# Expert weights loaded in partition-major row order, with token rows and hidden activations permuted to match

A Trainium2 kernel in raw Bass, reviewed for correctness before it was run.

## The reference

~~~python
import jax, jax.numpy as jnp
from jax import lax
import numpy as np
D_MODEL = 1024
BATCH = 1
SEQ = 256
DEPTH = 2
CTX_LEN = 256
GRID_W = 64
EPS = 1e-6
NA_HEADS = 8
NA_HEAD_DIM = 64
NA_WIDTH = NA_HEADS * NA_HEAD_DIM
NA_WIN_ROWS = 8
NA_WIN_COLS = 16
ROPE_THETA = 10000.0
ROT_HALF = NA_HEAD_DIM // 2
HG_HEADS = 4
HG_KEY_DIM = 128
HG_VAL_DIM = 128
HG_KEY_WIDTH = HG_HEADS * HG_KEY_DIM
HG_VAL_WIDTH = HG_HEADS * HG_VAL_DIM
HG_CHUNK = 64
GATE_FLOOR = 1e-30
IN_WIDTH = 3 * NA_WIDTH + 3 * HG_KEY_WIDTH + 2 * HG_VAL_WIDTH + 2 * D_MODEL
N_EXPERTS = 16
N_GROUPS = 4
EXPERTS_PER_GROUP = N_EXPERTS // N_GROUPS
TOP_K = 2
EXPERT_FF = 512
MASK_VALUE = -1e9
kernel_name = "hybrid_na_hgrn2_grouped_moe_dit"
def rms_norm(x, g):
    xf = x.astype(jnp.float32)
    y = xf * lax.rsqrt(jnp.mean(xf * xf, axis=-1, keepdims=True) + EPS)
    return (y * g.astype(jnp.float32)).astype(x.dtype)
def modulate(h, shift, scale):
    return h * (1 + scale) + shift
def to_heads(t, n):
    B, L, _ = t.shape
    return t.reshape(B, L, n, -1).transpose(0, 2, 1, 3)
def from_heads(t):
    B, H, L, d = t.shape
    return t.transpose(0, 2, 1, 3).reshape(B, L, H * d)
def split_columns(p):
    widths = (NA_WIDTH,) * 3 + (HG_KEY_WIDTH,) * 3 + (HG_VAL_WIDTH,) * 2 + (D_MODEL,) * 2
    offs = np.cumsum(widths)[:-1].tolist()
    return jnp.split(p, offs, axis=-1)
def axial_rope(L):
    t = jnp.arange(L, dtype=jnp.int32)
    row = (t // GRID_W).astype(jnp.float32)
    col = (t % GRID_W).astype(jnp.float32)
    inv = ROPE_THETA ** (-jnp.arange(0, ROT_HALF, 2, dtype=jnp.float32) / ROT_HALF)
    ang = jnp.concatenate([row[:, None] * inv, col[:, None] * inv], axis=-1)
    return jnp.cos(ang), jnp.sin(ang)
def apply_rope(x, cos, sin):
    xp = x.astype(jnp.float32).reshape(*x.shape[:-1], NA_HEAD_DIM // 2, 2)
    x1, x2 = xp[..., 0], xp[..., 1]
    out = jnp.stack([x1 * cos - x2 * sin, x1 * sin + x2 * cos], axis=-1)
    return out.reshape(x.shape).astype(x.dtype)
def na_indices(rows):
    wr = min(NA_WIN_ROWS, rows)
    L = rows * GRID_W
    t = jnp.arange(L, dtype=jnp.int32)
    r, col = t // GRID_W, t % GRID_W
    rs = jnp.clip(r - wr // 2, 0, rows - wr)
    cs = jnp.clip(col - NA_WIN_COLS // 2, 0, GRID_W - NA_WIN_COLS)
    kr = rs[:, None, None] + jnp.arange(wr, dtype=jnp.int32)[None, :, None]
    kc = cs[:, None, None] + jnp.arange(NA_WIN_COLS, dtype=jnp.int32)[None, None, :]
    full = (L, wr, NA_WIN_COLS)
    shape = (rows, GRID_W, wr * NA_WIN_COLS)
    idx = jnp.broadcast_to(kr * GRID_W + kc, full).reshape(shape)
    dr = jnp.broadcast_to(kr - r[:, None, None] + NA_WIN_ROWS - 1, full).reshape(shape)
    dc = jnp.broadcast_to(kc - col[:, None, None] + NA_WIN_COLS - 1, full).reshape(shape)
    return idx, dr, dc
def neighbourhood_attention(q_l, k_l, v_l, k_c, v_c, rel_bias, rows):
    B, H, L, dh = q_l.shape
    idx, dr, dc = na_indices(rows)
    scale = dh ** -0.5
    q_blocks = jnp.moveaxis(q_l.reshape(B, H, rows, GRID_W, dh), 2, 0)
    def block(args):
        q_b, idx_b, dr_b, dc_b = args
        k_g = k_l[:, :, idx_b]
        v_g = v_l[:, :, idx_b]
        s_win = jnp.einsum('bhqd,bhqkd->bhqk', q_b, k_g).astype(jnp.float32) * scale \
            + rel_bias[:, dr_b, dc_b].astype(jnp.float32)[None]
        s_ctx = jnp.einsum('bhqd,bhkd->bhqk', q_b, k_c).astype(jnp.float32) * scale
        p = jax.nn.softmax(jnp.concatenate([s_win, s_ctx], axis=-1), axis=-1).astype(v_l.dtype)
        nk = idx_b.shape[-1]
        return jnp.einsum('bhqk,bhqkd->bhqd', p[..., :nk], v_g) + jnp.einsum('bhqk,bhkd->bhqd', p[..., nk:], v_c)
    o = lax.map(block, (q_blocks, idx, dr, dc))
    return jnp.moveaxis(o, 0, 2).reshape(B, H, L, dh)
def context_attention(q_c, k_c, v_c):
    s = jnp.einsum('bhqd,bhkd->bhqk', q_c, k_c).astype(jnp.float32) * (q_c.shape[-1] ** -0.5)
    p = jax.nn.softmax(s, axis=-1).astype(v_c.dtype)
    return jnp.einsum('bhqk,bhkd->bhqd', p, v_c)
def layer_lower_bounds(raw):
    p = jax.nn.softmax(raw.astype(jnp.float32), axis=0)
    return jnp.cumsum(p, axis=0) - p[0:1]
def hgrn2_gates(f, lb):
    lb = lb.astype(jnp.float32).reshape(HG_HEADS, 1, HG_KEY_DIM)
    f = f.astype(jnp.float32)
    g = lb + (1 - lb) * jax.nn.sigmoid(f)
    log_g = jnp.log(jnp.maximum(g, GATE_FLOOR))
    k = (1 - lb) * jax.nn.sigmoid(-f)
    return k, log_g
def gla_chunked(q, k, v, log_g, s0):
    B, H, L, dk = q.shape
    n = L // HG_CHUNK
    out_dtype = v.dtype
    def chunks(t):
        return jnp.moveaxis(t.astype(jnp.float32).reshape(B, H, n, HG_CHUNK, t.shape[-1]), 2, 0)
    incl = jnp.tril(jnp.ones((HG_CHUNK, HG_CHUNK), dtype=bool))[..., None]
    def step(S, xs):
        qc, kc, vc, gc = xs
        b = jnp.cumsum(gc, axis=2)
        diff = b[:, :, :, None, :] - b[:, :, None, :, :]
        decay = jnp.where(incl, jnp.exp(jnp.where(incl, diff, 0.0)), 0.0)
        A = jnp.einsum('bhtsk,bhsk->bhts', decay * qc[:, :, :, None, :], kc)
        o = jnp.einsum('bhts,bhsv->bhtv', A, vc) + jnp.einsum('bhtk,bhkv->bhtv', qc * jnp.exp(b), S)
        b_last = b[:, :, -1:, :]
        S_new = jnp.exp(b_last[:, :, 0, :])[..., None] * S \
            + jnp.einsum('bhsk,bhsv->bhkv', kc * jnp.exp(b_last - b), vc)
        return S_new, o
    s_fin, o = lax.scan(step, s0, (chunks(q), chunks(k), chunks(v), chunks(log_g)))
    o = jnp.moveaxis(o, 0, 2).reshape(B, H, L, v.shape[-1])
    return o.astype(out_dtype), s_fin
def hgrn2_bidirectional(q_l, i_l, q_c, i_c, dirs):
    B = q_l.shape[0]
    o_lat, o_ctx = [], []
    for f_l, f_c, lb, flip in dirs:
        rev = (lambda t: t[:, :, ::-1]) if flip else (lambda t: t)
        k_c, lg_c = hgrn2_gates(f_c, lb)
        k_l, lg_l = hgrn2_gates(f_l, lb)
        s0 = jnp.zeros((B, HG_HEADS, HG_KEY_DIM, HG_VAL_DIM), jnp.float32)
        oc, s_ctx = gla_chunked(rev(q_c), rev(k_c), rev(i_c), rev(lg_c), s0)
        ol, _ = gla_chunked(rev(q_l), rev(k_l), rev(i_l), rev(lg_l), s_ctx)
        o_lat.append(rev(ol))
        o_ctx.append(rev(oc))
    return o_lat[0] + o_lat[1], o_ctx[0] + o_ctx[1]
def gated_head_norm(o, gate, gain):
    return from_heads(rms_norm(o, gain)) * jax.nn.silu(gate)
def merge_branches(o_na, o_hg, hg_gate, gate_na, gate_hg, hg_gain, w_na_o, w_hg_o, w_out):
    y_na = from_heads(o_na) @ w_na_o
    y_hg = gated_head_norm(o_hg, hg_gate, hg_gain) @ w_hg_o
    return (jax.nn.sigmoid(gate_na) * y_na + jax.nn.sigmoid(gate_hg) * y_hg) @ w_out
def parallel_mixer(h_lat, h_ctx, w_in, rel_bias, lb_f, lb_b, hg_gain, w_na_o, w_hg_o, w_out, with_ctx_out):
    B, L, _ = h_lat.shape
    rows = L // GRID_W
    (na_q_l, na_k_l, na_v_l, hq_l, hf_l, hb_l, hi_l, hg_l, ga_l, gh_l) = split_columns(h_lat @ w_in)
    (na_q_c, na_k_c, na_v_c, hq_c, hf_c, hb_c, hi_c, hg_c, ga_c, gh_c) = split_columns(h_ctx @ w_in)
    cos, sin = axial_rope(L)
    q_l = apply_rope(to_heads(na_q_l, NA_HEADS), cos, sin)
    k_l = apply_rope(to_heads(na_k_l, NA_HEADS), cos, sin)
    v_l = to_heads(na_v_l, NA_HEADS)
    k_c = to_heads(na_k_c, NA_HEADS)
    v_c = to_heads(na_v_c, NA_HEADS)
    o_na_l = neighbourhood_attention(q_l, k_l, v_l, k_c, v_c, rel_bias, rows)
    dirs = ((to_heads(hf_l, HG_HEADS), to_heads(hf_c, HG_HEADS), lb_f, False),
            (to_heads(hb_l, HG_HEADS), to_heads(hb_c, HG_HEADS), lb_b, True))
    o_hg_l, o_hg_c = hgrn2_bidirectional(to_heads(jax.nn.silu(hq_l), HG_HEADS), to_heads(hi_l, HG_HEADS),
                                         to_heads(jax.nn.silu(hq_c), HG_HEADS), to_heads(hi_c, HG_HEADS), dirs)
    y_l = merge_branches(o_na_l, o_hg_l, hg_l, ga_l, gh_l, hg_gain, w_na_o, w_hg_o, w_out)
    if not with_ctx_out:
        return y_l, None
    o_na_c = context_attention(to_heads(na_q_c, NA_HEADS), k_c, v_c)
    y_c = merge_branches(o_na_c, o_hg_c, hg_c, ga_c, gh_c, hg_gain, w_na_o, w_hg_o, w_out)
    return y_l, y_c
def grouped_moe(h, w_router, router_bias, w_gate, w_up, w_down):
    shp = h.shape
    t = h.reshape(-1, shp[-1])
    scores = jax.nn.sigmoid((t @ w_router).astype(jnp.float32))
    grouped = (scores + router_bias.astype(jnp.float32)).reshape(-1, N_GROUPS, EXPERTS_PER_GROUP)
    group_score = lax.top_k(grouped, TOP_K)[0].sum(-1)
    g_sel = jnp.argmax(group_score, axis=-1)
    in_group = (jnp.arange(N_GROUPS) == g_sel[:, None])[..., None]
    cand = jnp.where(in_group, grouped, MASK_VALUE).reshape(-1, N_EXPERTS)
    _, e_idx = lax.top_k(cand, TOP_K)
    w = jnp.take_along_axis(scores, e_idx, axis=-1)
    w = w / jnp.sum(w, axis=-1, keepdims=True)
    combine = jnp.sum(jax.nn.one_hot(e_idx, N_EXPERTS, dtype=jnp.float32) * w[..., None], axis=1).astype(t.dtype)
    out = jnp.zeros_like(t)
    for e in range(N_EXPERTS):
        h_e = jax.nn.silu(t @ w_gate[e]) * (t @ w_up[e])
        out = out + combine[:, e:e + 1] * (h_e @ w_down[e])
    return out.reshape(shp)
def setup_inputs(seed: int = 0) -> dict:
    key = jax.random.key(seed)
    ks = jax.random.split(key, 24)
    D = D_MODEL
    def nrm(k, shape, scale):
        return jax.random.normal(k, shape, jnp.float32) * scale
    return {
        'x': nrm(ks[0], (BATCH, SEQ, D), 1.0),
        'c': nrm(ks[1], (BATCH, D), 1.0),
        'ctx': nrm(ks[2], (BATCH, CTX_LEN, D), 1.0),
        'c_ctx': nrm(ks[3], (D,), 1.0),
        'w_ada': nrm(ks[4], (DEPTH, D, 6 * D), 0.5 * D ** -0.5),
        'b_ada': nrm(ks[5], (DEPTH, 6 * D), 0.02),
        'norm1_g': 1.0 + nrm(ks[6], (DEPTH, D), 0.02),
        'w_in': nrm(ks[7], (DEPTH, D, IN_WIDTH), D ** -0.5),
        'na_rel_bias': nrm(ks[8], (DEPTH, NA_HEADS, 2 * NA_WIN_ROWS - 1, 2 * NA_WIN_COLS - 1), 0.1),
        'hg_lower_fwd': nrm(ks[9], (DEPTH, HG_KEY_WIDTH), 0.1),
        'hg_lower_bwd': nrm(ks[10], (DEPTH, HG_KEY_WIDTH), 0.1),
        'hg_norm_g': 1.0 + nrm(ks[11], (DEPTH, HG_VAL_DIM), 0.02),
        'w_na_o': nrm(ks[12], (DEPTH, NA_WIDTH, D), NA_WIDTH ** -0.5),
        'w_hg_o': nrm(ks[13], (DEPTH, HG_VAL_WIDTH, D), HG_VAL_WIDTH ** -0.5),
        'w_out': nrm(ks[14], (DEPTH, D, D), D ** -0.5),
        'norm2_g': 1.0 + nrm(ks[15], (DEPTH, D), 0.02),
        'w_router': nrm(ks[16], (D, N_EXPERTS), D ** -0.5),
        'router_bias': nrm(ks[17], (N_EXPERTS,), 0.01),
        'w_gate': nrm(ks[18], (DEPTH, N_EXPERTS, D, EXPERT_FF), D ** -0.5),
        'w_up': nrm(ks[19], (DEPTH, N_EXPERTS, D, EXPERT_FF), D ** -0.5),
        'w_down': nrm(ks[20], (DEPTH, N_EXPERTS, EXPERT_FF, D), EXPERT_FF ** -0.5),
        'final_g': 1.0 + nrm(ks[21], (D,), 0.02),
    }
def reference(x, c, ctx, c_ctx, w_ada, b_ada, norm1_g, w_in, na_rel_bias, hg_lower_fwd, hg_lower_bwd,
              hg_norm_g, w_na_o, w_hg_o, w_out, norm2_g, w_router, router_bias, w_gate, w_up, w_down, final_g):
    n_ctx = ctx.shape[1]
    lb_f = layer_lower_bounds(hg_lower_fwd)
    lb_b = layer_lower_bounds(hg_lower_bwd)
    for l in range(DEPTH):
        last = l == DEPTH - 1
        sh1, sc1, g1, sh2, sc2, g2 = [m[:, None, :] for m in jnp.split(jax.nn.silu(c) @ w_ada[l] + b_ada[l], 6, axis=-1)]
        csh1, csc1, cg1, csh2, csc2, cg2 = jnp.split(jax.nn.silu(c_ctx) @ w_ada[l] + b_ada[l], 6, axis=-1)
        h_lat = modulate(rms_norm(x, norm1_g[l]), sh1, sc1)
        h_ctx = modulate(rms_norm(ctx, norm1_g[l]), csh1, csc1)
        y_lat, y_ctx = parallel_mixer(h_lat, h_ctx, w_in[l], na_rel_bias[l], lb_f[l], lb_b[l], hg_norm_g[l],
                                      w_na_o[l], w_hg_o[l], w_out[l], with_ctx_out=not last)
        x = x + g1 * y_lat
        h2_lat = modulate(rms_norm(x, norm2_g[l]), sh2, sc2)
        if last:
            x = x + g2 * grouped_moe(h2_lat, w_router, router_bias, w_gate[l], w_up[l], w_down[l])
        else:
            ctx = ctx + cg1 * y_ctx
            h2_ctx = modulate(rms_norm(ctx, norm2_g[l]), csh2, csc2)
            f = grouped_moe(jnp.concatenate([h2_ctx, h2_lat], axis=1), w_router, router_bias,
                            w_gate[l], w_up[l], w_down[l])
            ctx = ctx + cg2 * f[:, :n_ctx]
            x = x + g2 * f[:, n_ctx:]
    return rms_norm(x, final_g)
_drawn_inputs = setup_inputs
def setup_inputs(seed=0):
    import zlib
    import numpy as np
    out = dict(_drawn_inputs(seed))
    spreads = {}
    factors = {'norm1_g': 3.862,
     'na_rel_bias': 6.673,
     'hg_lower_fwd': 5.843,
     'hg_lower_bwd': 8.0,
     'hg_norm_g': 4.19,
     'final_g': 7.61,
     'norm2_g': 3.032}
    for name, (base, spread) in spreads.items():
        noise = np.random.default_rng([zlib.crc32(name.encode()), seed]).standard_normal(out[name].shape)
        drawn = base * np.exp(spread * noise) if base else spread * noise
        out[name] = __import__('jax').numpy.asarray(drawn.astype(out[name].dtype))
    for name, factor in factors.items():
        out[name] = (out[name] * factor).astype(out[name].dtype)
    return out
~~~

## The kernel before

This version passed the check below.

Parts that the change does not touch are left out, as marked.

~~~python
import numpy as np
import concourse.bass as bass
from concourse import mybir
from contextlib import ExitStack
D = 1024
SEG = 256
TOK = 2 * SEG
DEPTH = 2
P = 128
KT = D // P
GRID_W = 64
WIN_COLS = 16
NA_HEADS = 8
NA_DIM = 64
HG_HEADS = 4
EPS = 1e-6
N_EXPERTS = 16
N_GROUPS = 4
PER_GROUP = N_EXPERTS // N_GROUPS
FF = 512
SLOTS = 4
SLOT = 4096
LEVELS = 7
GATE_FLOOR = 1e-30
MASKED = -1e30
CAPACITY = 128
VEC_BADA = 0
VEC_N1 = VEC_BADA + DEPTH * 48
VEC_N2 = VEC_N1 + DEPTH * KT
VEC_FINAL = VEC_N2 + DEPTH * KT
VEC_LOWER = VEC_FINAL + KT
VEC_HGAIN = VEC_LOWER + 2 * DEPTH * HG_HEADS
VEC_COND = VEC_HGAIN + DEPTH
VEC_RBIAS = VEC_COND + 2 * KT
VEC_GIDX = VEC_RBIAS + N_EXPERTS
VEC_N = VEC_GIDX + 4
C_IDENT, C_ONES, C_ROT, C_COS, C_SIN, C_WMUL, C_WNEG, C_IOTA, C_BEFORE = 0, 128, 256, 384, 640, 896, 960, 1024, 1152
C_N = 1280
def build(nc, A, out, stop=99):
    f32, f32r, u8, i32 = mybir.dt.float32, mybir.dt.float32r, mybir.dt.uint8, mybir.dt.int32
    ALU, ACT, AX = mybir.AluOpType, mybir.ActivationFunctionType, mybir.AxisListType
    V, S, G, T = nc.vector, nc.scalar, nc.gpsimd, nc.tensor
# ... lines 43 to 59 left out
    ADA_GROUPS = ((0, 4), (4, 6), (6, 10), (10, 14), (14, 16), (16, 20), (20, 24))
    COND_AT = 6
# ... lines 62 to 94 left out
    KB = 1024
# ... lines 96 to 104 left out
    UNITS = 10
    SPARE_LANE = 3
# ... lines 107 to 112 left out
    END = C0 + 16 * KB
# ... lines 114 to 185 left out
    GATE, UP, DOWN = range(3)
    LANE = ((5, 1), (0, 3), (2, 4))
    LANES = SLOTS + 2
# ... lines 189 to 215 left out
    token_table = nc.dram_tensor("token_table", (TOK, D), f32, kind="Internal").ap()
    expert_table = nc.dram_tensor("expert_table", (N_EXPERTS * P, D), f32, kind="Internal").ap()
# ... lines 218 to 234 left out
    with ExitStack() as ctx:
        sem = {n: ctx.enter_context(nc.semaphore(n)) for n in names}
        slot_full = [ctx.enter_context(nc.semaphore(f"slot_full{i}")) for i in range(LANES)]
        bank = [ctx.enter_context(nc.psum_tensor(f"bank{i}", [P, 512], f32)) for i in range(8)]
# ... lines 239 to 310 left out
        signalled_by = ({
# ... lines 312 to 319 left out
            "dve": ("group_picked", "group_weighted", "hidden_ready", "upper_kept", "group_spread", "late_rows", "x_joined"),
            "act": ("gated", "cols_kept", "hidden_kept", "lower_kept", "early_rows"),
            "pool": ()})
        spent_by = ((("gate_done", 1), ("up_done", 1), ("y_done", 2)),
# ... lines 324 to 326 left out
        def total(ph, i, name, e, k):
            per = signals[name]
            static = sum(worth(p, name) for p in range(max(1, ph // 2 * 2), ph)) + 4 * per + per * e + k
            return sem[name], (static if i is None else i * (4 * per) + static)
        def by_fours(engine, ph, body):
            count = phases[ph][1]
# ... lines 333 to 351 left out
        PAIRED = 12
# ... lines 353 to 365 left out
        def ends_group(n):
            return n is not None and n + 1 == ada_group(n)[2]
        def beside_pair(l, p):
            if l == 0:
# ... lines 370 to 373 left out
        pairs_before = (0, len(pairs_of(0)))
        def rows(hp, all_segs):
            return slice(4 * hp, 4 * hp + 4) if all_segs else slice(4 * hp + 1, 4 * hp + 4, 2)
        def slot_low(key):
            return ring_lo[:, lane[slot_of(key)], :]
# ... lines 379 to 401 left out
            return [(0, 3), (0, 6), (0, 2), (0, 7), (1, 6)].index((l, s)) * KT + k + 1
        chunks_before, tiles_before = (0, 8 + 24), (0, 3 * KT)
        def gate_chunk(n):
            br, d = n // KT, n % KT
            key = ("in", 0, (8, 10)[br] + d // 4)
            return key, chunk_of(slot(key), KT, d % 4), chunk_of(slot_low(key), KT, d % 4), gate_hi[n % 2]
        def way_chunk(n):
            br, d = n // KT, n % KT
            key = (("nao", "hgo")[br], 0)
            return key, chunk_of(slot(key), 4, d), chunk_of(slot_low(key), 4, d), way_hi[n % 2]
        def out_chunk(d):
            key = ("out", 0, d // 4)
            return key, chunk_of(slot(key), KT, d % 4), chunk_of(slot_low(key), KT, d % 4), out_hi[d % 2]
        def std_of(l, h):
            return ors_more[:, h - 2, :] if l == 0 and h >= 2 else ors[:, h % 2, :]
        def halves(x, h):
            y = x.rearrange("p a (n two h) -> p a n two h", two=2, h=h)
            return y[:, :, :, 0, :], y[:, :, :, 1, :]
        @block.tensor
        def _(pe):
            def open_bank(key, who, side=False, at=None):
                if at is not None:
                    b = at
                    jobs[0] += 1
                    ready[key] = (b, jobs[0], "psum_ready")
                elif side:
                    b = 6 + sides[0] % 2
                    sides[0] += 1
                    ready[key] = (b, sides[0], "side_ready")
                else:
                    b = turns[0] % main_banks[0]
                    turns[0] += 1
                    jobs[0] += 1
                    ready[key] = (b, jobs[0], "psum_ready")
                if in_bank[b] is not None:
                    pe.wait_ge(*read_by(in_bank[b]))
                in_bank[b] = key
# ... lines 439 to 484 left out
            def tokens_by_halves(l, s, who, hi, lo, there=None):
                outs = [open_bank(("in", l, s, t), who) for t in range(4)]
                for k in range(KT):
                    key, _, w_low, w_high = near_row(l, s, k)
                    pe.wait_ge(sem["way_high"], way_no(l, s, k))
                    for x, name in ((hi, "tile_high"), (lo, "tile_low")):
                        if there is not None:
                            pe.wait_ge(sem[name], there + k + 1)
                        for t, o in enumerate(outs):
                            mm = T.matmul(o[:, :], x[:, k, t * P:(t + 1) * P], w_high[:], start=(k == 0 and x is hi), stop=False)
                    mm.then_inc(sem["row_over"], 1)
                    pe.wait_ge(sem["way_low"], way_no(l, s, k))
# ... lines 497 to 501 left out
            def features_by_halves(l, s, who, hi, lo, there=None):
                outs = [open_bank(("in", l, s, c), who) for c in range(4)]
                for k in range(KT):
                    key, _, w_low, w_high = near_row(l, s, k)
                    pe.wait_ge(sem["way_high"], way_no(l, s, k))
                    for x, name in ((hi, "tile_high"), (lo, "tile_low")):
                        if there is not None:
                            pe.wait_ge(sem[name], there + k + 1)
                        for c, o in enumerate(outs):
                            mm = T.matmul(o[:, :], w_high[:, c * P:(c + 1) * P], x[:, k, :], start=(k == 0 and x is hi), stop=False)
                    mm.then_inc(sem["row_over"], 1)
                    pe.wait_ge(sem["way_low"], way_no(l, s, k))
# ... lines 514 to 527 left out
            for l in range(DEPTH):
# ... lines 529 to 863 left out
                if l == 1:
                    pe.wait_ge(sem["hrow_ready"], 4)
                def dealt_experts():
                    def turn_rows(e):
# ... lines 868 to 892 left out
                    def turn_act(e):
                        pe.wait_ge(sem["act_made"], e + 1)
                        after(pe, "act_low", e)
                        for j in range(4):
# ... lines 897 to 1070 left out
                def narrow_experts(ph):
                    filled = loads_before(ph)
                    def weights(i, e, g):
                        m = 3 * e + g
                        full_at = 16 * (filled[m % LANES] + m // LANES + 1)
                        pe.wait_ge(slot_full[m % LANES], full_at if i is None else i * 32 + full_at)
                        return narrow_slab[m % LANES][:].rearrange("p (k n) -> p k n", k=(KT, KT, 4)[g])
                    def gather_cols(i, e, b):
# ... lines 1079 to 1092 left out
                    def into_hidden(i, e, n):
                        pe.wait_ge(*total(ph, i, "cols_kept", e - e % 4 + 3, 1))
                        gate, up = weights(i, e, 0), weights(i, e, 1)
                        pe.wait_ge(*total(ph, i, "hidden_ready", e - 1, 1))
                        pe.wait_ge(*total(ph, i, "gated", e - 1, 1))
                        for k in range(KT):
                            x = picked[:, n, k, (e % 4) * 64:(e % 4 + 1) * 64]
# ... lines 1100 to 1102 left out
                    def turn_hidden(i, e):
                        pe.wait_ge(*total(ph, i, "hidden_ready", e, 1))
                        pe.wait_ge(*total(ph, i, "hidden_kept", e - 1, 1))
                        if i is not None:
# ... lines 1107 to 1218 left out
        def _(sp):
# ... lines 1220 to 1239 left out
            for l in range(DEPTH):
# ... lines 1241 to 1247 left out
                    if loads[n] == ada_loads[(6, 22)[l]]:
                        sp.wait_ge(*is_ready(("o", l, HG_HEADS - 1)))
                        for r in range(4):
                            src = A["rel_bias_reversed"]
                            for h in range(NA_HEADS):
                                skew = bass.AP(src.tensor, ((l * NA_HEADS + h) * 15 + 7 - r) * 31 + 15 + 1 - GRID_W,
                                               [[1, GRID_W], [31, 4], [1, GRID_W]])
                                sp.dma_start(bias_skew[64 * (r % 2):64 * (r % 2) + 64, h, r // 2, :]
                                             .rearrange("p (a c) -> p a c", a=4), skew).then_inc(sem["bias_loaded"], 16)
                    sp.wait_ge(*slot_spent[last_in(n)])
                    fill(n)
                    n += 1
                if n < base or ("place", l) not in ready:
                    break
                w = (A["w_gate"], A["w_up"], A["w_down"])
                flat = [x.rearrange("l e (k p) n -> (l e) p k n", p=P) for x in w]
                def fill_expert(m, expert):
                    s, k = m % (SLOTS, LANES)[l], (KT, KT, 4)[m % 3]
                    src = flat[m % 3][expert] if isinstance(expert, int) else flat[m % 3][expert, :, :, :]
                    to = ring[:, s, :] if l == 0 else narrow_slab[s][:]
                    sp.dma_start(to.rearrange("p (k n) -> p k n", k=k), src).then_inc(slot_full[s], 16)
                def fill_spent(ph, i, e, m):
                    name, k = spent_by[l][(m - (SLOTS, LANES)[l]) % 3]
                    sp.wait_ge(*total(ph, i, name, e + (m - (SLOTS, LANES)[l]) // 3, k))
                def fill_slab(e, kind):
                    to, _, (there, _) = expert_slab(e, kind)
                    sp.dma_start(to[:].rearrange("p (k n) -> p k n", k=(KT, KT, 4)[kind]), flat[kind][e])\
                        .then_inc(there, 16)
                def store_y(e):
                    sp.wait_ge(sem["y_kept"], 2 * e + 2)
                    sp.dma_start(expert_table[e * P:(e + 1) * P, :], y_out[e % 2][:]).then_inc(sem[f"y_stored{e % 2}"], 16)
# ... lines 1279 to 1305 left out
                else:
                    for m in range(LANES):
# ... lines 1308 to 1311 left out
                        else:
                            sp.wait_ge(sem["hrow_ready"], 4)
                        fill_expert(m, l * N_EXPERTS + m // 3)
                    with sp.Fori(0, N_EXPERTS // 4 - 1) as i:
# ... lines 1316 to 1357 left out
        def _(act):
# ... lines 1359 to 1418 left out
            for l in range(DEPTH):
# ... lines 1420 to 1674 left out
                    break
                norm(("ms", l, 1), 2 * l + 1, lo, lambda k: (sem["x_updated"], 8 * l + k + 1), out_high if l == 0 else None)
                modulate(2 * l + 1, lo, gain2[:, l], mod[:, l, 3 * KT:4 * KT, :])
                S.activation(unused_std[:], epsv[:], ACT.Sigmoid)
                act.wait_ge(*is_ready(("route", l)))
                S.activation(scores_t[l][:, lo:TOK], result(("route", l))[:, lo:TOK], ACT.Copy)\
                    .then_inc(sem["route_done"], 1)
                def keep_scores():
                    act.wait_ge(*is_ready(("scores", l)))
                    S.activation(rt[l][0][:, 2 * l:4].rearrange("p t g e -> p (t g e)"),
                                 result(("scores", l))[:, 2 * l * N_EXPERTS:4 * N_EXPERTS], ACT.Sigmoid)\
                        .then_inc(sem["scores_ready"], 1)
                for t in range(4 if l == 0 else 0):
                    for half in range(2):
                        act.wait_ge(*is_ready(("rows", l, t, half)))
                        S.activation(hrow[:, t, half * 512:(half + 1) * 512], result(("rows", l, t, half))[:, :],
                                     ACT.Copy).then_inc(sem["rows_kept"], 1)
                    if t == 0:
                        keep_scores()
                    else:
                        act.wait_ge(sem["rows_kept"], 2 * t)
                        act.dma_start(token_table[(t - 1) * P:t * P, :], hrow[:, t - 1, :]).then_inc(sem["tokens_stored"], 16)
                if l == 0:
                    act.wait_ge(sem["rows_kept"], 8)
                    act.dma_start(token_table[3 * P:4 * P, :], hrow[:, 3, :]).then_inc(sem["tokens_stored"], 16)
                for t in range(2 * l, 4 if l == 1 else 0):
                    for half in range(2):
                        act.wait_ge(*is_ready(("rows", l, t, half)))
                        S.activation(hrow_hi[:, t, half * 512:(half + 1) * 512], result(("rows", l, t, half))[:, :],
                                     ACT.Copy).then_inc(sem["hrow_hi_ready"], 1)
                    if t == 2:
                        keep_scores()
                def dealt_experts():
                    def split_high(e, kind):
                        w, _, there = expert_slab(e, kind)
                        act.wait_ge(*there)
                        if half_of(e, kind) is high[kind]:
                            after(act, ("gate_over", "up_over", "down_over")[kind], e * (2 if kind == DOWN else 1))
                        else:
                            act.wait_ge(sem["gate_over"], N_EXPERTS)
                        S.activation(half_of(e, kind)[:], w[:], ACT.Copy)\
                            .then_inc(sem[("gate_high", "up_high", "down_high")[kind]], 1)
                    def keep_feed(e):
                        after(act, "up_over", e - 1)
# ... lines 1719 to 1722 left out
                    def make_silu(e):
                        act.wait_ge(sem["gate_over"], e + 1)
                        after(act, "act_made", e)
                        S.activation(f_silu[:], bank[0][:, :], ACT.Silu).then_inc(sem["silu_made"], 1)
                    def keep_y(e):
                        if e >= 2:
# ... lines 1729 to 1780 left out
                def experts(ph):
                    filled = loads_before(ph)[0]
                    def split_high(i, e, g):
                        m = 3 * e + g
                        s = m % SLOTS
                        full_at = 16 * (filled + m // SLOTS + 1)
                        act.wait_ge(slot_full[s], full_at if i is None else i * 48 + full_at)
                        name, k = (("gate_done", 1), ("up_done", 1), ("y_done", 2))[(m - 2) % 3]
                        act.wait_ge(*total(ph, i, name, (m - 2) // 3, k))
# ... lines 1790 to 1796 left out
                    def slot_weights(i, e):
# ... lines 1798 to 1800 left out
                        S.activation(unused[:, lo:TOK], bank[4][:, lo:TOK], ACT.Copy,
                                     accum_out=slot_weight[:, e % 2:e % 2 + 1]).then_inc(sem["slot_weight_ready"], 1)
                    def keep_picked(i, e):
                        act.wait_ge(*total(ph, i, "up_done", e - 1, 1))
# ... lines 1805 to 1808 left out
                    def expert(i, e, last):
                        act.wait_ge(*total(ph, i, "gate_done", e, 1))
                        act.wait_ge(*total(ph, i, "act_ready", e - 1, 1))
                        S.activation(silu[:], bank[0][:, :], ACT.Silu).then_inc(sem["silu_ready"], 1)
                        split_high(i, e, 2)
                        act.wait_ge(*total(ph, i, "act_turned", e, 1))
# ... lines 1815 to 1836 left out
                def narrow_experts(ph):
                    def keep_cols(i, e, n, b):
                        act.wait_ge(*total(ph, i, "cols_gathered", e, 1))
                        act.wait_ge(*total(ph, i, "hidden_done", e - e % 4 - (5 if i is None else 1), 1))
                        S.activation(picked[:, n, 2 * (e % 4):2 * (e % 4) + 2, :].rearrange("p k c -> p (k c)"),
                                     bank[b][:, :], ACT.Copy).then_inc(sem["cols_kept"], 1)
                    def keep_gated(i, e):
                        act.wait_ge(*total(ph, i, "hidden_done", e, 1))
                        act.wait_ge(*total(ph, i, "hidden_ready", e - 1, 1))
                        S.activation(gated[64:128, :], bank[0][0:64, :], ACT.Silu).then_inc(sem["gated"], 1)
                    def keep_hidden(i, e):
                        act.wait_ge(*total(ph, i, "hidden_turned", e, 1))
# ... lines 1849 to 1889 left out
                with act.If(crowded > capacity[l]):
                    if l == 0:
                        act.wait_ge(sem["rows_back"], 16)
                        S.activation(hrow_hi[:], hrow_back[:], ACT.Copy).then_inc(sem["back_hi"], 1)
                        experts(1)
                    else:
# ... lines 1896 to 1978 left out
        def _(dve):
# ... lines 1980 to 1990 left out
            V.tensor_tensor(lowtmp[:, 1], raw[:, 0], lowtmp[:, 0], ALU.subtract)
            V.tensor_tensor(lowtmp[:, 2], raw[:, 1], lowtmp[:, 0], ALU.subtract).then_inc(sem["lower_ready"], 1)
            dve.wait_ge(sem["lower_ready"], 2)
            link(V.tensor_tensor(lowtmp[:, 3], lowtmp[:, 1], lowtmp[:, 2], ALU.add))
# ... lines 1995 to 2059 left out
            for l in range(DEPTH):
# ... lines 2061 to 2075 left out
                def row_low(s, k):
                    _, w, low, high = near_row(l, s, k)
                    dve.wait_ge(sem["way_high"], way_no(l, s, k))
                    V.tensor_tensor(low, w, high[:].bitcast(f32), ALU.subtract).then_inc(sem["way_low"], 1)
                norm(2 * l, 0, None if l else tile_low)
                if l == 1:
# ... lines 2082 to 2084 left out
                def near_low(n):
                    if n < 8:
                        _, w, low, high = near_chunk(l, n)
                        dve.wait_ge(sem["chunk_high"], chunks_before[l] + n + 1)
                        V.tensor_tensor(low, w, high[:].bitcast(f32), ALU.subtract).then_inc(sem["chunk_low"], 1)
                near_low(0)
                near_low(1)
# ... lines 2092 to 2235 left out
                def low_half(low, x, high, done):
                    V.tensor_tensor(low, x, high.bitcast(f32), ALU.subtract).then_inc(sem[done], 1)
                def gate_low(n):
                    if n < 16:
# ... lines 2240 to 2357 left out
                idx = vec[:, VEC_GIDX:VEC_GIDX + 4].unsqueeze(1)
                flat = [x[:, t0:4].rearrange("p t g e -> p (t g) e") for x in rt[l]]
                scores, biased, eq, cand, oh1, oh2, sel, m1, m2, mn, gs, ing = flat
                def first_max(x, hot, mx, n):
                    shape = [P, n, 4]
# ... lines 2363 to 2428 left out
                def route_by_expert():
                    link(V.tensor_tensor(sel, oh1, oh2, ALU.add))
                    link(V.tensor_tensor(sel, sel, ing[:, 0:nt, :].rearrange("p t g -> p (t g)").unsqueeze(2)
                                         .to_broadcast(shape), ALU.mult))
                    hot = chosen[:, t0:4].rearrange("p t (g e) -> p (t g) e", e=PER_GROUP)
                    V.tensor_copy(hot, sel).then_inc(sem["chosen_ready"], 1)
                    link(V.tensor_tensor(sel, sel, scores, ALU.mult))
                    wide = [P, nt, N_EXPERTS]
                    by_token = sel.rearrange("p (t g) e -> p t (g e)", g=4)
                    link(V.tensor_reduce(m2[:, 0:nt, 1:2], by_token, AX.X, ALU.add))
                    link(V.reciprocal(m2[:, 0:nt, 2:3], m2[:, 0:nt, 1:2]))
                    link(V.tensor_tensor(weight[:, t0:4, 0:N_EXPERTS], by_token, m2[:, 0:nt, 2:3].to_broadcast(wide), ALU.mult))
                    for t in range(t0, 4):
                        for half in range(2):
                            dve.wait_ge(sem["hrow_hi_ready"], 2 * (t - t0) + half + 1)
                            a = slice(half * 512, (half + 1) * 512)
                            V.tensor_tensor(hrow_lo[:, t, a], result(("rows", l, t, half))[:, :], hrow_hi[:, t, a].bitcast(f32),
                                            ALU.subtract).then_inc(sem["hrow_ready"], 1)
                    dve.wait_ge(*is_ready(("place", l)))
                    link(V.scalar_tensor_tensor(pl, result(("place", l))[:, t0 * N_EXPERTS:4 * N_EXPERTS]
                                                .rearrange("p (t e) -> p t e", e=N_EXPERTS), 1.0, chosen[:, t0:4, :],
                                                ALU.add, ALU.mult))
                    V.tensor_scalar(pl, pl, -1.0, None, ALU.add).then_inc(sem["place_ready"], 1)
                    dve.wait_ge(sem["place_ready"], l + 1)
                    link(V.tensor_reduce(crowd[:], result(("place", l))[:, 4 * N_EXPERTS:5 * N_EXPERTS], AX.X, ALU.max))
                    V.tensor_copy(crowd_int[:], crowd[:]).then_inc(sem["crowd_ready"], 1)
                    dve.wait_ge(sem["crowd_ready"], l + 1)
                if l == 0:
                    route_to_slots()
                else:
                    route_by_expert()
                def dealt_experts():
                    def split_low(e, kind):
                        w, low, _ = expert_slab(e, kind)
                        dve.wait_ge(sem[("gate_high", "up_high", "down_high")[kind]], e + 1)
                        V.tensor_tensor(low[:], w[:], half_of(e, kind)[:].bitcast(f32), ALU.subtract)\
                         .then_inc(sem[("gate_low", "up_low", "down_low")[kind]], 1)
                    def keep_feed(e):
                        for half in range(2):
                            a = slice(4 * half, 4 * half + 4)
                            dve.wait_ge(sem["feed_high"], 2 * e + half + 1)
                            V.tensor_tensor(feed_lo[e % 2][:, a, :].rearrange("p k c -> p (k c)"), bank[2 + half][:, :],
                                            feed_hi[e % 2][:, a, :].rearrange("p k c -> p (k c)").bitcast(f32),
                                            ALU.subtract).then_inc(sem["feed_low"], 1)
                    split_low(0, GATE)
                    keep_feed(0)
                    split_low(0, UP)
                    rows_and_shares()
                    split_low(1, GATE)
                    for e in range(N_EXPERTS):
                        if e + 1 < N_EXPERTS:
                            keep_feed(e + 1)
                        dve.wait_ge(sem["silu_made"], e + 1)
                        dve.wait_ge(sem["up_over"], e + 1)
                        after(dve, "turned_act", e)
                        V.tensor_tensor(f_acts[:], bank[1][:, :], f_silu[:], ALU.mult).then_inc(sem["act_made"], 1)
                        if e + 1 < N_EXPERTS:
                            split_low(e, DOWN)
                        dve.wait_ge(sem["act_high"], e + 1)
                        V.tensor_tensor(f_acts_lo[:].rearrange("p k c -> p (k c)"), bank[5][:, :],
                                        f_acts_hi[:].rearrange("p k c -> p (k c)").bitcast(f32),
                                        ALU.subtract).then_inc(sem["act_low"], 1)
                        if e + 1 < N_EXPERTS:
                            split_low(e + 1, UP)
                        if e + 2 < N_EXPERTS:
                            split_low(e + 2, GATE)
                        elif e + 1 < N_EXPERTS:
                            split_low(e + 1, DOWN)
                def join_tokens():
                    def join(t):
                        dve.wait_ge(sem["tok_scaled"], t + 1)
# ... lines 2500 to 2502 left out
                    def add(sg, ds):
                        dve.wait_ge(sem["tok_turned"], 2 * sg + 2)
                        for d in ds:
                            a = slice(sg * SEG, (sg + 1) * SEG)
                            got = bank[4 * sg + d // 2][:, d % 2 * SEG:(d % 2 + 1) * SEG]
                            V.scalar_tensor_tensor(xT[:, d, a], got, mod[:, l, 5 * KT + d, 1 - sg:2 - sg],
# ... lines 2509 to 2516 left out
                def experts(ph):
                    def make_pick(i, e):
                        dve.wait_ge(*total(ph, i, "pickw_turned", e - 2, 1))
                        at_e = phases[ph][0] + e if i is None else i * 4 + (phases[ph][0] + e)
                        wide = [P, nt, P]
                        hot = pick[:, e % 2, t0:4, :]
# ... lines 2523 to 2529 left out
                    def keep_picked(i, e):
                        for half in range(2):
                            a = slice(4 * half, 4 * half + 4)
                            dve.wait_ge(*total(ph, i, "picked_hi_ready", e, half + 1))
                            V.tensor_tensor(picked_lo[:, a, :].rearrange("p k c -> p (k c)"), bank[2 + half][:, :],
                                            picked_hi[:, a, :].rearrange("p k c -> p (k c)").bitcast(f32),
                                            ALU.subtract).then_inc(sem["picked_lo_ready"], 1)
                    def split_low(i, e, g):
                        s = (3 * e + g) % SLOTS
                        dve.wait_ge(*total(ph, i, "w_hi_ready", e, g + 1))
                        V.tensor_tensor(ring_lo[:, s, :], ring[:, s, :], w_hi[(3 * e + g) % 2][:].bitcast(f32),
                                        ALU.subtract).then_inc(sem["own_lo_ready"], 1)
                    def expert(i, e, last):
                        if not last:
                            make_pick(i, e + 1)
                        dve.wait_ge(*total(ph, i, "slot_weight_ready", e, 1))
                        dve.wait_ge(*total(ph, i, "scattered", e - 4 - e % 2, 8))
                        V.tensor_scalar(spread[:, e % 4, lo:TOK], bank[4][:, lo:TOK], 0.0, None, ALU.not_equal)\
                         .then_inc(sem["spread_ready"], 1)
                        dve.wait_ge(*total(ph, i, "silu_ready", e, 1))
                        dve.wait_ge(*total(ph, i, "up_done", e, 1))
                        dve.wait_ge(*total(ph, i, "act_turned", e - 1, 1))
                        V.scalar_tensor_tensor(acts[:], bank[1][:, :], slot_weight[:, e % 2:e % 2 + 1], silu[:],
                                               ALU.mult, ALU.mult).then_inc(sem["act_ready"], 1)
                        split_low(i, e, 2)
                        dve.wait_ge(*total(ph, i, "acts_hi_ready", e, 1))
                        V.tensor_tensor(acts_lo[:].rearrange("p k c -> p (k c)"), bank[5][:, :],
                                        acts_hi[:].rearrange("p k c -> p (k c)").bitcast(f32),
                                        ALU.subtract).then_inc(sem["acts_lo_ready"], 1)
                        if not last:
                            split_low(i, e + 1, 0)
                            keep_picked(i, e + 1)
                        for half in range(2):
                            a = slice(half * 512, (half + 1) * 512)
                            dve.wait_ge(*total(ph, i, "y_hi_ready", e, half + 1))
                            V.tensor_tensor(y_lo[:, e % 2, a], bank[6 + half][:, :], y_hi[:, e % 2, a].bitcast(f32),
                                            ALU.subtract).then_inc(sem["y_lo_ready"], 1)
                        for d in range(KT if e % 2 else 0):
                            dve.wait_ge(*total(ph, i, "scattered", e - 1, d + 1))
# ... lines 2569 to 2578 left out
                def narrow_experts(ph):
                    def pick_group(i, e, own):
                        dve.wait_ge(*total(ph, i, "cols_gathered", e - 1, 1))
                        for n in range(1 if own else 4):
                            at_e = slice(phases[ph][0] + e, phases[ph][0] + e + 4) if own else i * 4 + (phases[ph][0] + n)
                            wide = [P, nt, 4, 64] if own else [P, nt, 64]
                            to = (pick4[:, t0:4, :].rearrange("p t (e c) -> p t e c", c=64) if own
# ... lines 2586 to 2593 left out
                        for n in range(1 if own else 4):
                            at_e = slice(phases[ph][0] + e, phases[ph][0] + e + 4) if own else i * 4 + (phases[ph][0] + n)
                            wide = [P, nt, 4, 64] if own else [P, nt, 64]
                            a = slice(0, 256) if own else slice(n * 64, (n + 1) * 64)
                            to, hot = pickw4[:, t0:4, a], pick4[:, t0:4, a].bitcast(f32)
                            if own:
                                to, hot = [x.rearrange("p t (e c) -> p t e c", c=64) for x in (to, hot)]
                            op = V.tensor_tensor(to, hot, weight[:, t0:4, at_e].unsqueeze(3 if own else 2).to_broadcast(wide),
                                                 ALU.mult)
                        op.then_inc(sem["group_weighted"], 4)
                    def keep_spread(i, e, n):
                        dve.wait_ge(*total(ph, i, "pairs_turned", e + 3, 1))
                        dve.wait_ge(*total(ph, i, "pairs_scattered", e - (5 if i is None else 1), 1))
                        V.tensor_copy(spread4[:, n].rearrange("p a c -> p (a c)"), bank[2][:, :])                         .then_inc(sem["group_spread"], 4)
                    def make_hidden(i, e):
                        dve.wait_ge(*total(ph, i, "gated", e, 1))
                        dve.wait_ge(*total(ph, i, "hidden_turned", e - 1, 1))
                        V.tensor_tensor(hidden[64:128, :], bank[0][64:128, :], gated[64:128, :], ALU.mult)                         .then_inc(sem["hidden_ready"], 1)
                    def keep_upper(i, e):
                        r = 64 * (e % 2)
                        dve.wait_ge(*total(ph, i, "halves_done", e, 1))
                        dve.wait_ge(*total(ph, i, "pairs_scattered", e - e % 2 - 3, 1))
                        V.tensor_copy(y_pair[r:r + 64, (e // 2) % 2, 512:1024], bank[3][64:128, :])                         .then_inc(sem["upper_kept"], 1)
                    def join(i, worth_each):
                        dve.wait_ge(*total(ph, i, "sums_turned", -4, 4))
                        for half in range(2):
                            dve.wait_ge(*total(ph, i, "sums_done", 0, worth_each * (2 * half + 2)))
                            V.tensor_copy(y_rows[:, 1, half * 512:(half + 1) * 512], bank[5 + 2 * half][:, :])                             .then_inc(sem["late_rows"], 2 * worth_each)
                        for d in range(KT):
                            dve.wait_ge(*total(ph, i, "sums_turned", 0, worth_each * (d // 2 + 1)))
                            V.scalar_tensor_tensor(xT[:, d, SEG:TOK], bank[d // 2][:, (d % 2) * SEG:(d % 2 + 1) * SEG],
                                                   mod[:, l, 5 * KT + d, 0:1], xT[:, d, SEG:TOK], ALU.mult, ALU.add)                             .then_inc(sem["x_joined"], worth_each)
                    open_phase(dve, "dve", ph)
# ... lines 2627 to 2654 left out
                with dve.If(crowded > capacity[l]):
                    count = phases[2 * l + 1][1]
                    for r in range(count // N_EXPERTS):
                        a = slice(over_at + r * N_EXPERTS, over_at + (r + 1) * N_EXPERTS)
                        V.tensor_scalar(place[:, t0:4, a], pl, -float(capacity[l] * (r + 1)), None, ALU.add)
                        op = V.tensor_copy(weight[:, t0:4, a], weight[:, t0:4, 0:N_EXPERTS])
                    op.then_inc(sem["over_ready"], 1)
                    dve.wait_ge(sem["over_ready"], l + 1)
                    if l == 0:
                        dve.wait_ge(sem["back_hi"], 1)
                        V.tensor_tensor(hrow_lo[:], hrow_back[:], hrow_hi[:].bitcast(f32), ALU.subtract)\
                         .then_inc(sem["back_lo"], 1)
                        experts(1)
# ... lines 2668 to 2681 left out
def constants():
# ... lines 2683 to 2692 left out
    c[:, C_COS:C_COS + SEG] = np.repeat(np.tile(np.cos(ang).T, (2, 1)), 2, axis=0)
    c[:, C_SIN:C_SIN + SEG] = np.repeat(np.tile(np.sin(ang).T, (2, 1)), 2, axis=0)
# ... lines 2695 to 2710 left out
def kernel(**inputs):
# ... lines 2712 to 2738 left out
    aps = {n: nc.dram_tensor(f"in_{n}", x.shape, _mybir.dt.from_np(x.dtype), kind="ExternalInput").ap()
           for n, x in arrays.items()}
    out = nc.dram_tensor("out_yT", (D, SEG), _mybir.dt.float32, kind="ExternalOutput").ap()
# ... lines 2742 to 2745 left out
~~~

## The change

Each expert slab is now loaded so that partition p holds consecutive weight rows p·K to p·K+K−1, which makes every partition's read from DRAM one contiguous run in place of K scattered rows. To keep each contraction paired correctly, token rows are stored with column k·128+c holding feature c·8+k. The gated hidden activations are stored with column k·128+c holding hidden feature c·4+k. Two view helpers, `dealt` and `in_turn`, fold both permutations into copies, multiplies and a subtract that already existed, so no instruction is added.

~~~diff
--- before.py
+++ after.py
@@ -413,8 +413,13 @@
             key = ("out", 0, d // 4)
             return key, chunk_of(slot(key), KT, d % 4), chunk_of(slot_low(key), KT, d % 4), out_hi[d % 2]
         def std_of(l, h):
             return ors_more[:, h - 2, :] if l == 0 and h >= 2 else ors[:, h % 2, :]
+        def dealt(x, k, half=None):
+            y = x.rearrange("p (k c) -> p k c", k=k)
+            return y if half is None else y[:, :, half * P // 2:(half + 1) * P // 2]
+        def in_turn(x, k):
+            return x.rearrange("p (c k) -> p k c", k=k)
         def halves(x, h):
             y = x.rearrange("p a (n two h) -> p a n two h", two=2, h=h)
             return y[:, :, :, 0, :], y[:, :, :, 1, :]
         @block.tensor
@@ -1259,9 +1264,9 @@
                     n += 1
                 if n < base or ("place", l) not in ready:
                     break
                 w = (A["w_gate"], A["w_up"], A["w_down"])
-                flat = [x.rearrange("l e (k p) n -> (l e) p k n", p=P) for x in w]
+                flat = [x.rearrange("l e (p k) n -> (l e) p k n", p=P) for x in w]
                 def fill_expert(m, expert):
                     s, k = m % (SLOTS, LANES)[l], (KT, KT, 4)[m % 3]
                     src = flat[m % 3][expert] if isinstance(expert, int) else flat[m % 3][expert, :, :, :]
                     to = ring[:, s, :] if l == 0 else narrow_slab[s][:]
@@ -1686,9 +1691,9 @@
                         .then_inc(sem["scores_ready"], 1)
                 for t in range(4 if l == 0 else 0):
                     for half in range(2):
                         act.wait_ge(*is_ready(("rows", l, t, half)))
-                        S.activation(hrow[:, t, half * 512:(half + 1) * 512], result(("rows", l, t, half))[:, :],
+                        S.activation(dealt(hrow[:, t, :], KT, half), in_turn(result(("rows", l, t, half))[:, :], KT),
                                      ACT.Copy).then_inc(sem["rows_kept"], 1)
                     if t == 0:
                         keep_scores()
                     else:
@@ -1699,9 +1704,9 @@
                     act.dma_start(token_table[3 * P:4 * P, :], hrow[:, 3, :]).then_inc(sem["tokens_stored"], 16)
                 for t in range(2 * l, 4 if l == 1 else 0):
                     for half in range(2):
                         act.wait_ge(*is_ready(("rows", l, t, half)))
-                        S.activation(hrow_hi[:, t, half * 512:(half + 1) * 512], result(("rows", l, t, half))[:, :],
+                        S.activation(dealt(hrow_hi[:, t, :], KT, half), in_turn(result(("rows", l, t, half))[:, :], KT),
                                      ACT.Copy).then_inc(sem["hrow_hi_ready"], 1)
                     if t == 2:
                         keep_scores()
                 def dealt_experts():
@@ -2440,11 +2445,10 @@
                     link(V.tensor_tensor(weight[:, t0:4, 0:N_EXPERTS], by_token, m2[:, 0:nt, 2:3].to_broadcast(wide), ALU.mult))
                     for t in range(t0, 4):
                         for half in range(2):
                             dve.wait_ge(sem["hrow_hi_ready"], 2 * (t - t0) + half + 1)
-                            a = slice(half * 512, (half + 1) * 512)
-                            V.tensor_tensor(hrow_lo[:, t, a], result(("rows", l, t, half))[:, :], hrow_hi[:, t, a].bitcast(f32),
-                                            ALU.subtract).then_inc(sem["hrow_ready"], 1)
+                            V.tensor_tensor(dealt(hrow_lo[:, t, :], KT, half), in_turn(result(("rows", l, t, half))[:, :], KT),
+                                            dealt(hrow_hi[:, t, :].bitcast(f32), KT, half), ALU.subtract).then_inc(sem["hrow_ready"], 1)
                     dve.wait_ge(*is_ready(("place", l)))
                     link(V.scalar_tensor_tensor(pl, result(("place", l))[:, t0 * N_EXPERTS:4 * N_EXPERTS]
                                                 .rearrange("p (t e) -> p t e", e=N_EXPERTS), 1.0, chosen[:, t0:4, :],
                                                 ALU.add, ALU.mult))
@@ -2480,9 +2484,9 @@
                             keep_feed(e + 1)
                         dve.wait_ge(sem["silu_made"], e + 1)
                         dve.wait_ge(sem["up_over"], e + 1)
                         after(dve, "turned_act", e)
-                        V.tensor_tensor(f_acts[:], bank[1][:, :], f_silu[:], ALU.mult).then_inc(sem["act_made"], 1)
+                        V.tensor_tensor(dealt(f_acts[:], 4), in_turn(bank[1][:, :], 4), in_turn(f_silu[:], 4), ALU.mult).then_inc(sem["act_made"], 1)
                         if e + 1 < N_EXPERTS:
                             split_low(e, DOWN)
                         dve.wait_ge(sem["act_high"], e + 1)
                         V.tensor_tensor(f_acts_lo[:].rearrange("p k c -> p (k c)"), bank[5][:, :],
@@ -2548,9 +2552,10 @@
                          .then_inc(sem["spread_ready"], 1)
                         dve.wait_ge(*total(ph, i, "silu_ready", e, 1))
                         dve.wait_ge(*total(ph, i, "up_done", e, 1))
                         dve.wait_ge(*total(ph, i, "act_turned", e - 1, 1))
-                        V.scalar_tensor_tensor(acts[:], bank[1][:, :], slot_weight[:, e % 2:e % 2 + 1], silu[:],
+                        V.scalar_tensor_tensor(dealt(acts[:], 4), in_turn(bank[1][:, :], 4), slot_weight[:, e % 2:e % 2 + 1],
+                                               in_turn(silu[:], 4),
                                                ALU.mult, ALU.mult).then_inc(sem["act_ready"], 1)
                         split_low(i, e, 2)
                         dve.wait_ge(*total(ph, i, "acts_hi_ready", e, 1))
                         V.tensor_tensor(acts_lo[:].rearrange("p k c -> p (k c)"), bank[5][:, :],
@@ -2607,9 +2612,9 @@
                         V.tensor_copy(spread4[:, n].rearrange("p a c -> p (a c)"), bank[2][:, :])                         .then_inc(sem["group_spread"], 4)
                     def make_hidden(i, e):
                         dve.wait_ge(*total(ph, i, "gated", e, 1))
                         dve.wait_ge(*total(ph, i, "hidden_turned", e - 1, 1))
-                        V.tensor_tensor(hidden[64:128, :], bank[0][64:128, :], gated[64:128, :], ALU.mult)                         .then_inc(sem["hidden_ready"], 1)
+                        V.tensor_tensor(dealt(hidden[64:128, :], 4), in_turn(bank[0][64:128, :], 4), in_turn(gated[64:128, :], 4), ALU.mult)                         .then_inc(sem["hidden_ready"], 1)
                     def keep_upper(i, e):
                         r = 64 * (e % 2)
                         dve.wait_ge(*total(ph, i, "halves_done", e, 1))
                         dve.wait_ge(*total(ph, i, "pairs_scattered", e - e % 2 - 3, 1))
~~~

## The check

The check is the build for the chip, then a run in the instruction-level simulator with its race detector on. The run must end, and the outputs must be finite and agree with the reference within bounds. The ways it can end:

A. it passes
B. a data race: two accesses to the same memory (SBUF, PSUM or DRAM) that nothing orders, a PSUM bank conflict among them
C. a semaphore race: a wait that different increments can meet, or an increment or clear that is not ordered with a wait and can change what the wait sees
D. deadlock or hang: instructions wait on each other for ever, whether the build finds the cycle, the simulator stops, or the run times out
E. NaN or inf turns up in an output or on the way
F. wrong values: finite, but they differ from the reference by more than the check allows
G. a read of memory that was never written or still holds another tile's data, or an access out of bounds
H. the build refuses the kernel: no space, an operand or instruction that the hardware rules do not allow, or a check of the builder such as low-precision accumulation
I. the chip stops the program with an error

## The review, before the run

**Weight layout.** `flat` becomes `"l e (p k) n -> (l e) p k n"`. Gate and up use K=8, so slab chunk k on partition p holds row 8p+k. Down uses K=4, so it holds row 4p+k. `fill_expert` and `fill_slab`, the visible fills, both take `flat`, so the dealt, wide and narrow paths change together. The destination view, the byte count and the +16 per load are unchanged. Each partition's source run is now 16 KiB. The high/low splits are elementwise on the slab and do not care about row order.

**Token rows.** `in_turn` views a 512-column result as [P, 8, 64], element (k, c) being column 8c+k. For a given half this is feature 8(64·half+c)+k. `dealt(..., KT, half)` writes it to column 128k+64·half+c. A 128-column chunk k therefore gives feature 8p+k on partition p, matching the slab. The two halves cover c in 0..63 and 64..127 of every chunk, so all 1024 columns are written. `half=0` is not `None`, so half zero is sliced correctly.

**Layer 0.** `hrow` goes to `token_table` already permuted. The store waits for `rows_kept` at 2t or 8, meaning both halves of its tile. Row gathers keep column order. The overflow path copies `hrow_back` into `hrow_hi` and subtracts elementwise, so it inherits the permutation exactly once.

**Layer 1.** `hrow_hi` and `hrow_lo` use the same views, including the bitcast operand. Two tiles times two halves give four increments of `hrow_ready`, which the visible waits for 4 require.

**Hidden activations.** `f_acts`, `acts` and `hidden[64:128]` are each written through `dealt(..., 4)` from `in_turn` reads of both up and silu/gated, all [.., 4, 128]. Column 128k+c gets feature 4c+k, matching the down slab after the 128-column transposes. All three producers are converted. The slot weight is per partition, so it is unaffected. The down product's columns are D in natural order, so y, `expert_table` and the `xT` additions need no inverse. The router result is a separate matmul and does not read these rows.

**Ordering.** No wait or increment moves. `act_made`, `act_ready` and `hidden_ready` still follow one instruction that writes the whole operand, so the transposes see finished data. Buffer reuse still waits on `turned_act`, `act_turned` and `hidden_turned`.

**Least trusted place: layer-1 `hrow_hi`.** The two halves used to be separate 512-column blocks and are now interleaved runs of 64. DVE may read half 0 of tile 3 after `hrow_hi_ready` reaches 3 while ScalarE writes half 1. The byte sets are disjoint: [128k, 128k+64) against [128k+64, 128k+128). Only a detector that compared bounding ranges would object. In time, DVE also runs the routing chain and tile 2 first.

**Operand legality.** Views are partition plus two free dims. The same kernel already passes three-dimensional views to `scalar_tensor_tensor` and `tensor_tensor`. Permuted PSUM reads stay inside one bank at 4-byte offsets. The strided reads cost speed, not correctness. `make_hidden` still has only one SBUF tensor input, so no quadrant mismatch arises. At most one tensor input comes from PSUM, as the Trainium skill's PSUM page requires.

**Uninitialised reads and numerics.** Every column read later is written. Contraction sums are regrouped across chunks, a rounding-level change. A layer-1 routing flip would need a near tie.

**Residual risk.** Transpose and gather code on TensorE is not shown. It must use contiguous 128-column chunks, which the unchanged `(k c)` layouts of `feed_hi`, `picked_hi` and `f_acts_hi` imply. A second loader of expert weights outside `flat` would break the pairing, but none is visible.

A 86%, B 4%, C 1%, D 1%, E 1%, F 4%, G 1%, H 2%, I 0%.

Forecast: A.

## The result

The version passed the check. It also gave the right result on a Trainium2 chip.

## Which parts matter

Each of these was run through the same check:

- the change without its part at lines 2444 to 2446 (from `a = slice(half * 512, (half + 1) * 512)`) of the kernel before: failed with a data race ("RaceCondition: Single-core race (core 0) / READ(hrow_hi_159) without proper synchronization with prior op WRITE(hrow_hi_159) which is Activation instruction #741, but this READ is only synchronized with Activation instructions through #740. / Prior Instruction I-11330 : ACT Activation wait:S[psum_ready]>=394 out=[dt.float32r@hrow_hi_159_set+3136:[[4096, 128], [128, 8], [1, 64]]] in=[dt.float32@bank7_set:[[512, 128], [1, 8], [8, 64]], 0, 1, 0] func=ActivationFunctionType.Copy  update:S[hrow_hi_ready]++1")
- the change without its part at lines 2484 to 2484 (from `V.tensor_tensor(f_acts[:], bank[1][:, :], f_silu[:], ALU.mult).then_in`) of the kernel before: gave wrong values ("output 0 (1, 256, 1024): relative error 9.189e-01 (under 2e-2 is asked for); farthest at (0, 70, 389): -43.702667236328125 for 9.955307006835938")
- the change without its part at lines 2552 to 2611 (from `V.scalar_tensor_tensor(acts[:], bank[1][:, :], slot_weight[:, e % 2:e `) of the kernel before: gave wrong values ("output 0 (1, 256, 1024): relative error 5.087e-01 (under 2e-2 is asked for); farthest at (0, 2, 200): -17.33224105834961 for 29.74230194091797")

## Why

The change rests on one rule. The slab, the token rows and the hidden activations must agree on which feature chunk k holds at partition p.

**Slabs.** `"l e (p k) n -> (l e) p k n"` puts row 8p+k (gate, up) or 4p+k (down) at partition p of chunk k. The visible fills, `fill_expert` and `fill_slab`, both read `flat`, so the visible expert paths change together.

**Token rows.** With `in_turn(..., KT)`, element (k, c) of one half is column 8c+k. `dealt(..., KT, half)` writes it to column 128k+64·half+c. Column 128k+p therefore holds feature 8p+k, which is the slab's order. The two halves fill all 1024 columns.

**The layer 1 split is a tight place for ordering.** ScalarE writes `hrow_hi` one half at a time, and DVE starts its subtract for a half at `dve.wait_ge(sem["hrow_hi_ready"], 2 * (t - t0) + half + 1)`. With t0 = 2, tile 3 half 0 waits for 3, and half 1's write is the fourth.

So nothing orders DVE's half 0 read against ScalarE's half 1 write. They are safe because their columns are disjoint: [128k, 128k+64) against [128k+64, 128k+128).

The run without lines 2444 to 2446 shows what a small slip does. The old read takes columns 0..511, of which 256 now belong to half 1. The tool reported a race on `hrow_hi`, with the write at `+3136`. That is 3·1024+64, so tile 3, half 1. The read was "only synchronized with Activation instructions through #740", and the write is #741.

The full version keeps the same wait and passes, so the detector accepts these disjoint interleaved SBUF bytes, although their bounding ranges overlap. Tile 2 is probably protected by `keep_scores()`, which follows both of its halves on ScalarE; DVE's wait on those scores is in lines left out. Without that part, `hrow_lo` would also subtract mismatched features. The race came first, so that error was not observed.

**Layer 0 rows.** They are stored permuted in `token_table`. The store of tile t-1 waits for `rows_kept` at 2t and the last store waits for 8, so both halves are complete. No run removes this edit alone.

**Hidden activations.** `dealt(..., 4)` writes column 128k+c from column 4c+k of both the up product and the silu. Leaving `f_acts` in natural order pairs natural features with permuted `w_down` rows: relative error 9.189e-01. Leaving `acts` and `hidden` in natural order gives 5.087e-01. Each is an ordering of values only, since no wait moves.

The output of the down product runs over `n`, which the rearrange leaves alone, so no inverse is needed.

**What the evidence does not settle.** The third run removes `acts` and `hidden` together and does not separate them. `acts` is used in VectorE's `experts(ph)`, and its visible call, `experts(1)`, stands under `dve.If(crowded > capacity[l])`. Nothing shown says whether that branch was taken, so the overflow path rests on reading. Changing `flat` alone, or the row permutation alone, was not run. No timing is shown, so whether the longer source runs are faster is open.

## On a chip

The result states that this version was also right on a Trainium2 chip, so for the inputs run there the value question is closed. No chip timing is shown, and whether either run entered the overflow branch is shown by nothing.

## The review in hindsight

The forecast was right. The deciding step was working out the column map for both sides of the contraction and then finding a place where two engines touch the same tile without an order: DVE reading half 0 of tile 3 at count 3 while ScalarE writes half 1. Its disjoint ranges, [128k, 128k+64) against [128k+64, 128k+128), are the reason the version passes. The run that restores the old read raced at exactly that write.

One sentence there carries no weight: "In time, DVE also runs the routing chain and tile 2 first." That is an argument from timing and orders nothing. The race report shows the pair is unordered, so for these two accesses to `hrow_hi` safety rests on the disjoint bytes, not on time. The worry about bounding ranges was fair and is answered by the pass.

## What to carry to other kernels

When a contraction axis is reordered, list every producer and consumer of that axis and check that each holds the same feature at the same chunk and partition. One producer left in natural order gave finite, wrong outputs here. When a write of one half changes from a block to interleaved runs, recheck every reader that waits for that half alone. A read that was disjoint by column range can overlap the other half's bytes with no semaphore changed, as the run with the old read showed.
